# A change to a kernel

A Trainium2 kernel in raw Bass for eight cores. Each change is traced through the code before it is run; then its result is given, and at the end why.

## The inputs

From the reference program:

~~~python
D_MODEL = 1024
BATCH = 1
SEQ = 1024
DEPTH = 1
MIX_WIDTH = D_MODEL
GLA_WIDTH = MIX_WIDTH // 2
GLA_HEADS = 4
GLA_DV = GLA_WIDTH // GLA_HEADS
GLA_DK = GLA_DV // 2
GLA_GATE_RANK = 16
GLA_GATE_NORMALIZER = 16.0
GLA_CHUNK = 64
SB_WIDTH = MIX_WIDTH - GLA_WIDTH
SB_HEAD_DIM = 64
SB_HEADS = SB_WIDTH // SB_HEAD_DIM
SB_BLOCK = 128
MEM_LEN = 256
MEM_HEADS = 4
MEM_HEAD_DIM = D_MODEL // MEM_HEADS
D_FF = -(-8 * D_MODEL // (3 * 256)) * 256
RMS_EPS = 1e-6
GLA_QK_W = GLA_HEADS * GLA_DK
GLA_V_W = GLA_HEADS * GLA_DV
IN_SIZES = (GLA_QK_W, GLA_QK_W, GLA_V_W, GLA_V_W, GLA_GATE_RANK, SB_WIDTH, SB_WIDTH, SB_WIDTH)
D_IN = sum(IN_SIZES)
kernel_name = "hybrid_gla_stickbreaking_memxattn_swiglu"
_drawn_inputs = setup_inputs
def setup_inputs(seed: int = 0) -> dict:
    key = jax.random.key(seed)
    ks = jax.random.split(key, 24)
    f32 = jnp.float32
    def w(k, shape, fan_in):
        return jax.random.normal(k, (DEPTH,) + shape, f32) * (fan_in ** -0.5)
    def gain(k, n):
        return 1.0 + 0.01 * jax.random.normal(k, (DEPTH, n), f32)
    return {
        "x": jax.random.normal(ks[0], (BATCH, SEQ, D_MODEL), f32),
        "mem": jax.random.normal(ks[1], (BATCH, MEM_LEN, D_MODEL), f32),
        "mix_norm_w": gain(ks[2], D_MODEL),
        "w_in": w(ks[3], (D_MODEL, D_IN), D_MODEL),
        "w_gk_up": w(ks[4], (GLA_GATE_RANK, GLA_QK_W), GLA_GATE_RANK),
        "b_gk": 0.1 * jax.random.normal(ks[5], (DEPTH, GLA_QK_W), f32),
        "gla_norm_w": gain(ks[6], GLA_DV),
        "sb_norm_w": gain(ks[7], SB_HEAD_DIM),
        "w_out": w(ks[8], (MIX_WIDTH, D_MODEL), MIX_WIDTH),
        "xattn_norm_w": gain(ks[9], D_MODEL),
        "mem_norm_w": gain(ks[10], D_MODEL),
        "w_mq": w(ks[11], (D_MODEL, D_MODEL), D_MODEL),
        "w_mkv": w(ks[12], (D_MODEL, 2 * D_MODEL), D_MODEL),
        "mq_norm_w": gain(ks[13], MEM_HEAD_DIM),
        "mk_norm_w": gain(ks[14], MEM_HEAD_DIM),
        "w_mo": w(ks[15], (D_MODEL, D_MODEL), D_MODEL),
        "ffn_norm_w": gain(ks[16], D_MODEL),
        "w_gate_up": w(ks[17], (D_MODEL, 2 * D_FF), D_MODEL),
        "w_down": w(ks[18], (D_FF, D_MODEL), D_FF),
    }
def setup_inputs(seed=0):
    import zlib
    import numpy as np
    out = dict(_drawn_inputs(seed))
    spreads = {}
    factors = {'mix_norm_w': 4.708,
     'b_gk': 3.433,
     'gla_norm_w': 8.0,
     'sb_norm_w': 8.0,
     'xattn_norm_w': 8.0,
     'mem_norm_w': 8.0,
     'mq_norm_w': 8.0,
     'mk_norm_w': 8.0,
     'ffn_norm_w': 8.0}
    for name, (base, spread) in spreads.items():
        noise = np.random.default_rng([zlib.crc32(name.encode()), seed]).standard_normal(out[name].shape)
        drawn = base * np.exp(spread * noise) if base else spread * noise
        out[name] = __import__('jax').numpy.asarray(drawn.astype(out[name].dtype))
    for name, factor in factors.items():
        out[name] = (out[name] * factor).astype(out[name].dtype)
    return out
~~~

## The kernel

This version passes the check below. Parts that the changes do not touch are left out, as marked.

~~~python
from contextlib import ExitStack
import concourse.bass as bass
from concourse import mybir
ACT = mybir.ActivationFunctionType
ALU = mybir.AluOpType
AX = mybir.AxisListType
F32 = mybir.dt.float32
F32R = mybir.dt.float32r
BF16 = mybir.dt.bfloat16
CORES = 8
P = 128
SEQ = 1024
D = 1024
KT = D // P
TT = SEQ // P
HALF = 512
MEM = 256
# ... lines 18 to 24 left out
SBH, SBD = 8, 64
UNITS = 2 * SBH
CHUNK = 256
NCH = DFF // CHUNK
PRIOR = SEQ - P
# ... lines 30 to 33 left out
PANELS = [("vs", 4), ("gg", 4), ("qs", 4), ("qg", 2), ("vg", 4), ("ks", 4), ("mk0", 4), ("mk1", 4), ("mv0", 4),
          ("wo0", 4), ("wo1", 4), ("mq0", 4), ("mq1", 4), ("mv1", 4), ("mo0", 4), ("mo1", 4)]
for _c in range(NCH):
    PANELS.append((f"gu{_c}", 4))
    if _c >= 2:
        PANELS.append((f"dn{_c - 2}", 2))
# ... lines 40 to 46 left out
FIRST, PIECES = piece_table()
COUNT = dict(PANELS)
def piece_of(name, j):
    if name in ("gu0", "gu1"):
        return FIRST["gu0"] + j // 2 * 4 + (name == "gu1") * 2 + j % 2
# ... lines 52 to 79 stand in the diff
HI_COUNT = [HI_ON[:p + 1].count(HI_ON[p]) for p in range(PIECES)]
LO_COUNT = [LO_ON[:p + 1].count(LO_ON[p]) for p in range(PIECES)]
OUT_PARTS = [(0, 0, HALF), (1, HALF, HALF + CHUNK), (1, HALF + CHUNK, 2 * HALF)]
GROUPS = [(f"kg{_t}", (7, 6, 0, 1, 2, 3, 4, 5)[_t]) for _t in range(TT)]
GROUPS += [("vs0", 7), ("vs1", 6), ("vs2", 0), ("lrT0", 4), ("lrT1", 5), ("rb0", 2), ("rb1", 3),
# ... lines 85 to 87 left out
for _g in range(8):
    GROUPS.append((f"ks{_g}", (2, 3, 0, 4, 2, 3, 0, 1)[_g]))
    if _g == 2:
        GROUPS.append(("S", 1))
# ... lines 92 to 95 left out
GROUPS += [(f"z{u}", (2, 0)[u % 2]) for u in range(UNITS)] + [(f"aT{u}", 3 + u % 2) for u in range(UNITS)]
GROUPS += [("o0", 1), ("o1", 5), ("osum0", 2), ("osum1", 2)]
GROUPS += [(f"mem{g}", 6 + g % 2) for g in range(6)]
GROUPS += [("mixT0", 0), ("wo0", 2), ("wo1", 3), ("x2T0", 0), ("kh0", 6), ("kh1", 7), ("kh2", 4), ("kh3", 5),
           ("x2T1", 1), ("mq0", 2), ("mq1", 3), ("qT0", 6), ("mem6", 4), ("qT1", 7), ("sc0", 0), ("sc1", 1), ("mem7", 5),
           ("pT0", 2), ("pT1", 3), ("ov0", 6), ("ov1", 7), ("mo0", 2), ("mo1", 3), ("x3T0", 0), ("x3T1", 1)]
GROUPS += [(f"gu{c}", 4 + c % 3) for c in range(NCH)] + [(f"hT{c}", c % 2) for c in range(NCH)] + [("dn0", 2), ("dn1", 3)]
# ... lines 103 to 109 left out
def last_uses():
    ends = {"vs": f"vs{TT - 1}", "vg": "S", "ks": "ks7", "mk0": "mem1", "mk1": "mem3", "mv0": "mem5", "mv1": "mem7"}
    group, count, n = {}, {}, 0
    order = sorted((piece_of(name, j), name, j) for name, pieces in PANELS for j in range(pieces))
# ... lines 114 to 122 left out
class Steps:
    def __init__(self, eng, sem):
        self.eng, self.sem, self.done = eng, sem, 0
    def mark(self, ins):
        ins.then_inc(self.sem, 1)
        self.done += 1
        return self.done
    def settle(self, upto=None):
        self.eng.wait_ge(self.sem, upto or self.done)
def build(nc, io):
    with ExitStack() as ctx:
        BASE = 16512
        def at(name, kb, shape, dt=F32):
            return nc.alloc_sbuf_tensor_at(name, shape, dt, offset=BASE + int(kb * 1024))
        def sem(name):
            return ctx.enter_context(nc.semaphore(name))
        raw = [at(f"raw{s}", kb, [P, 1024]) for s, kb in enumerate(RAW_AT)]
        wlo = [at(f"wlo{s}", kb, [P, 1024], F32R) for s, kb in enumerate(RAW_AT)]
        whi = [at(f"whi{s}", kb, [P, 1024], F32R) for s, kb in enumerate(HI_AT)]
        X = 68
        xhi = at("xhi", X, [P, KT, SEQ], F32R)
        xraw = at("xraw", X + 32, [P, KT, SEQ])
        xlo = at("xlo", X + 32, [P, KT, SEQ], F32R)
        XN = 132
        xn = [at(f"xn{s}", XN + 4 * s, [P, D]) for s in range(4)]
        xthi = [at(f"xthi{s}", XN + 8 + 4 * s, [P, D], F32R) for s in range(2)]
        xtlo = [at(f"xtlo{s}", XN + 4 * s, [P, D], F32R) for s in range(2)]
        ks = at("ks", XN, [P, 4, SEQ])
        G = 148
        kgt = at("kgt", G, [P, TT, 256])
        pre = at("pre", G + 8, [P, 2, SEQ])
        gt = at("gt", G + 16, [P, 2, SEQ])
# ... lines 155 to 157 left out
        lrt = at("lrt", G + 20, [3 * RANK, SEQ], F32R)
# ... lines 159 to 168 left out
        mraw = at("mraw", G + 8, [P, KT, MEM])
        mlo = at("mlo", G + 8, [P, KT, MEM], F32R)
        mhi = at("mhi", G + 16, [P, KT, MEM], F32R)
        kraw = at("kraw", G, [P, 2, D])
        V = 172
        vs = at("vs", V, [P, TT, 512])
        kgraw = at("kgraw", V, [P, KT, KG])
        kglo = at("kglo", V, [P, KT, KG], F32R)
        kghi = at("kghi", V + 8.5, [P, KT, KG], F32R)
        diag = at("diag", V + 17.5, [P, TT, P])
        xres = at("xres", V, [P, D])
        q_sb = at("q_sb", V + 4, [P, D])
# ... lines 181 to 187 stand in the diff
        qtok = at("qtok", 195, [P, 768])
        kgT = at("kgT", 197, [P, 2, P])
        wgu = at("wgu", 195, [3 * RANK, 256])
        wgu_split = at("wgu_split", 196, [3 * RANK, 256], F32R)
# ... lines 192 to 208 stand in the diff
        hidlo = [at(f"hidlo{i}", 190 + i, [P, 2, P], F32R) for i in range(2)]
        C = 204.125
        ident = at("ident", C, [P, P])
        ones = at("ones", C + 0.5, [P, P])
        gmask = at("gmask", C + 1, [P, P])
# ... lines 214 to 219 left out
        kss, kln, krs = small[:, 44:52], small[:, 52:60], small[:, 60:68]
# ... lines 221 to 225 left out
        ps_all = ctx.enter_context(nc.psum_tensor("ps_all", [P, 8, HALF], F32))
# ... lines 227 to 230 left out
        raw_landed = [sem(f"raw_landed{s}") for s in range(len(RAW_AT))]
        hi_made = {e: sem(f"hi_made_{e}") for e in ("act", "dve")}
        lo_made = {e: sem(f"lo_made_{e}") for e in ("dve",)}
        w_used = sem("w_used")
# ... lines 235 to 247 left out
        mem_hi, mem_lo, kcomb_ready, kr_ready, kn_ready = (sem(n) for n in ("mem_hi", "mem_lo", "kcomb_ready", "kr_ready", "kn_ready"))
# ... lines 249 to 256 left out
        def wait_full(eng, name):
            b, n = BANK[name]
            eng.wait_ge(bank_full[b], n + 1)
        def wait_evacuated(eng, name):
            b, n = BANK[name]
            eng.wait_ge(bank_free[b], n + 1)
        def wait_bank(eng, name):
            b, n = BANK[name]
            if n:
                eng.wait_ge(bank_free[b], n)
# ... lines 267 to 270 left out
        def w_hi_of(p):
            return whi[HI_SLOT[p][0]]
        def w_lo_of(p):
            return wlo[RAW_SLOT[p][0]]
        def landed(eng, p):
            s = RAW_SLOT[p][0]
            nth = sum(RAW_SLOT[q][0] == s for q in range(p + 1))
            eng.wait_ge(raw_landed[s], 16 * nth)
        def wait_used(eng, p):
            if p in USED_GROUP:
                wait_full(eng, USED_GROUP[p])
            else:
                eng.wait_ge(w_used, USED_COUNT[p])
# ... lines 284 to 289 stand in the diff
        def turned_group(which, n):
            return f"ov{n}" if which == "ov" else f"{which}T{n}"
        def column_parts(k):
            return [slice(0, HALF), slice(HALF, SEQ)] if k == 0 else [slice(0, SEQ)]
        block = ctx.enter_context(nc.Block())
        @block.sync
        def _(sp):
            def piece(p):
                s, before = RAW_SLOT[p]
                if before >= 0:
                    wait_used(sp, before)
                sp.dma_start(raw[s][:], io["weights"][p]).then_inc(raw_landed[s], 16)
            def pieces(a, b):
                for p in range(a, b):
                    piece(p)
# ... lines 305 to 314 left out
            for k in range(KT):
                for n, c in enumerate(column_parts(k)):
# ... lines 317 to 322 left out
            pieces(FIRST["vs"], FIRST["vs"] + 4)
            for t in range(TT):
                tile(t, io["x_n"][t])
            pieces(FIRST["gg"], 13)
            for t in range(2):
                tile(TT + t, io["mem_n"][t])
            pieces(13, FIRST["ks"])
            for t in range(2):
                earlier_tile(t)
            pieces(FIRST["ks"], FIRST["ks"] + 4)
            for t in range(2, TT - 1):
                earlier_tile(t)
# ... lines 335 to 344 stand in the diff
            sp.wait_ge(out_landed, 16 * len(OUT_PARTS))
        @block.gpsimd
        def _(pool):
            st = Steps(pool, pool_step)
            pool.memset(ones[:], 1.0).then_inc(ones_ready, 1)
            for t, v in ((ident, 0.0), (gmask, 1.0), (negm, MASKED)):
                st.mark(pool.memset(t[:], v))
            st.settle()
# ... lines 353 to 355 left out
            st.mark(select(ident, ALU.not_equal, 1.0))
            st.mark(select(gmask, ALU.is_ge, 0.0))
            st.mark(select(negm, ALU.is_ge, 0.0))
            st.settle()
            st.mark(pool.tensor_copy(ident_b[:], ident[:]))
# ... lines 361 to 365 left out
        def _(pe):
            def three(dst, s_hi, s_lo, m_hi, m_lo, first, last):
                pe.matmul(dst, s_hi, m_hi, start=first, stop=False, skip_group_check=True)
                pe.matmul(dst, s_lo, m_hi, start=False, stop=False, skip_group_check=True)
                return pe.matmul(dst, s_hi, m_lo, start=False, stop=last, skip_group_check=True)
# ... lines 371 to 391 left out
            def transposes(group, srcs, wait=True):
                if wait:
                    wait_bank(pe, group)
                for j, src in enumerate(srcs):
# ... lines 396 to 486 left out
            def key_group(g, ks_=range(KT)):
                f, hf = g // 2, g % 2
                for k in ks_:
                    p, s_hi, s_lo = panel_k("ks", k, 2)
                    if k == 0:
                        wait_bank(pe, f"ks{g}")
# ... lines 493 to 498 left out
                    if k == KT - 1:
                        ins.then_inc(full(f"ks{g}"), 1)
# ... lines 501 to 567 left out
            def scores(d):
                pr, hf = d // 2, d % 2
                units, c = (2 * d, 2 * d + 1), slice(hf * HALF, (hf + 1) * HALF)
                if d == 0:
                    wait_evacuated(pe, "qsT")
                wait_evacuated(pe, f"ks{d}")
                for u in units:
                    wait_bank(pe, f"z{u}")
                for r, u in enumerate(units):
                    rows = slice(SBD * r, SBD * r + SBD)
                    ins = pe.matmul(bank(f"z{u}"), qsT[rows, pr, :], ks[rows, pr, c], start=True, stop=hf == 1, skip_group_check=True)
                    if hf == 1:
                        ins.then_inc(full(f"z{u}"), 1)
                if hf == 0:
                    for u in units:
                        pe.matmul(bank(f"z{u}")[:, 0:P], ident_b[:], negm_b[:], start=False, stop=True,
                                  skip_group_check=True).then_inc(full(f"z{u}"), 1)
            def turned(d):
                for u in (2 * d, 2 * d + 1):
                    pe.wait_ge(sb_att, u + 1)
                    transposes(f"aT{u}", [att[u % 4][:, j * P:(j + 1) * P] for j in range(4)])
            def values(d):
                pr, hf = d // 2, d % 2
                o = f"o{pr // 2}"
                if d % 4 == 0:
                    wait_bank(pe, o)
                if d == 0:
                    for t in range(6, TT):
                        wait_evacuated(pe, f"vs{t}")
                for u in (2 * d, 2 * d + 1):
                    wait_evacuated(pe, f"aT{u}")
                for j in range(4):
                    for r in range(2):
                        h = 2 * pr + r
                        ins = pe.matmul(bank(o)[SBD * r:SBD * r + SBD, pr % 2 * P:(pr % 2 + 1) * P],
                                        vs[:, 4 * hf + j, h * SBD:(h + 1) * SBD], attT[r][:, j, :], start=d % 4 == 0 and j == 0,
                                        stop=hf == 1 and j == 3, skip_group_check=True)
                ins.then_inc(full(o) if d % 4 == 3 else sb_av, 1)
            def output_sums(n):
                pe.wait_ge(blocks_ready, 1)
                pe.wait_ge(o_sq, n + 1)
                wait_bank(pe, f"osum{n}")
                pe.matmul(bank(f"osum{n}")[:, 0:2 * P], ones[:], osq[:, 2 * P * n:2 * P * (n + 1)], start=True,
                          stop=True).then_inc(full(f"osum{n}"), 1)
            def memory_group(g, ks_=range(KT)):
                name = ("mk0", "mk1", "mv0", "mv1")[g // 2]
# ... lines 614 to 618 left out
                token_group(name, f"mem{g}", bank(f"mem{g}"), lambda k: mhi[:, k, tk], lambda k: mlo[:, k, tk], wait_k=mem_ready,
                            last_use=g % 2 == 1, ks_=ks_)
            def memory_steps(a, b):
                for n in range(a, b):
                    memory_group(n // KT, [n % KT])
            done = 0
            def more_memory(n):
                nonlocal done
# ... lines 627 to 648 stand in the diff
                        if k % 2 == 0:
                            pe.wait_ge(o_hi, (k - 4) // 2 + 1)
                            pe.wait_ge(o_lo, (k - 4) // 2 + 1)
                    elif k % 4 == 0:
                        pe.wait_ge(hT_hi, HT_HALF[which] + k // 4 + 1)
# ... lines 654 to 658 left out
            def token_out(name, which, buf, ks_=range(KT)):
                token_group(name, name, bank(name), lambda k: hT[buf][0][:, k, :], lambda k: hT[buf][1][:, k, :], wait_k=ht_ready(which), ks_=ks_)
            token_out("wo0", "mix", "a")
            token_out("wo1", "mix", "a", range(0, 4))
            wait_evacuated(pe, "wo0")
            transposes("x2T0", [xres[:, k * P:(k + 1) * P] for k in range(4)])
            token_out("wo1", "mix", "a", range(4, 8))
            pe.wait_ge(kn_ready, 2)
            for q in range(4):
                g = f"kh{q}"
                transposes(g, [kraw[:, n, (2 * q + k) * P:(2 * q + k + 1) * P] for k in range(2) for n in range(2)])
            wait_evacuated(pe, "wo1")
            transposes("x2T1", [xres[:, k * P:(k + 1) * P] for k in range(4, 8)])
            token_out("mq0", "x2", "b")
            token_out("mq1", "x2", "b")
# ... lines 674 to 677 left out
            for n in range(2):
# ... lines 679 to 682 left out
                for h in range(2 * n, 2 * n + 2):
                    for f in range(2):
                        ins = pe.matmul(bank(f"sc{n}")[:, (h % 2) * MEM:(h % 2 + 1) * MEM], qT[:, 2 * h + f, :], khat[:, 2 * h + f, :],
# ... lines 686 to 691 left out
            for n in range(2):
                for g in range(4 + 2 * n, 6 + 2 * n):
                    wait_evacuated(pe, f"mem{g}")
                wait_evacuated(pe, f"pT{n}")
                wait_bank(pe, f"ov{n}")
                for k in range(4 * n, 4 * n + 4):
                    for m in range(2):
                        ins = pe.matmul(bank(f"ov{n}")[:, (k % 4) * P:(k % 4 + 1) * P], vmem[:, m, k * P:(k + 1) * P],
                                        probt[:, 2 * (k // 2) + m, :], start=m == 0, stop=m == 1, skip_group_check=True)
# ... lines 701 to 703 left out
            wait_evacuated(pe, "mo0")
            transposes("x3T0", [xres[:, k * P:(k + 1) * P] for k in range(4)])
            token_out("mo1", "ov", "a", range(4, 8))
            def down(c):
                pe.wait_ge(f_hi, c + 1)
                wait_evacuated(pe, f"hT{c}")
                last = c == NCH - 1
# ... lines 711 to 735 left out
        def _(act):
            st = Steps(act, act_step)
            def high(name, first=0, count=None):
                for j in range(first, COUNT[name] if count is None else first + count):
                    p = piece_of(name, j)
                    if HI_ON[p] == "act":
                        landed(act, p)
                        may_write_hi(act, p)
                        act.activation(w_hi_of(p)[:], raw[RAW_SLOT[p][0]][:], ACT.Identity).then_inc(hi_made["act"], 1)
            def squares(a, b):
                for t in range(a, b):
                    act.wait_ge(xn_landed[t % 4], 16 * (t // 4 + 1))
                    act.activation(xn[t % 4][:], xn[t % 4][:], ACT.Square, accum_out=ssq[:, t:t + 1]).then_inc(xn_squared, 1)
            def inverse_root(dst, ln, src, scale, ready):
                st.mark(act.activation(ln, src, ACT.Ln, bias=EPS, scale=scale))
                st.settle()
                act.activation(dst, ln, ACT.Exp, scale=-0.5).then_inc(ready, 1)
# ... lines 753 to 771 left out
            def value_tile(t):
                wait_full(act, f"vs{t}")
                act.activation(vs[:, t, :], bank(f"vs{t}"), ACT.Identity, scale=rstd[:, t:t + 1]).then_inc(freed(f"vs{t}"), 1)
# ... lines 775 to 778 left out
            for hf in range(2):
                wait_full(act, f"lrT{hf}")
                act.activation(lrt[:, hf * HALF:(hf + 1) * HALF], bank(f"lrT{hf}")[0:3 * RANK, :], ACT.Copy).then_inc(freed(f"lrT{hf}"), 1)
            for hf in range(2):
                wait_full(act, f"rb{hf}")
                act.activation(rb[:, hf * HALF:(hf + 1) * HALF], bank(f"rb{hf}"), ACT.Copy).then_inc(freed(f"rb{hf}"), 1)
# ... lines 785 to 823 left out
            inverse_root(rstd[:, TT:TT + 2], lnv[:, TT:TT + 2], ssq[:, TT:TT + 2], 1.0 / D, rstd_ready)
# ... lines 825 to 827 left out
            high("vg")
# ... lines 829 to 833 left out
            high("ks")
# ... lines 835 to 844 left out
            high("mk0")
            for h in range(GH):
                wait_full(act, f"go{h % 2}")
                n = st.mark(act.activation(gsq[:, h, :], bank(f"go{h % 2}")[:, h // 2 * GDV:(h // 2 + 1) * GDV], ACT.Square,
                                           accum_out=gss[:, h:h + 1]))
            st.settle(n)
            inverse_root(grs, gln, gss, 1.0 / GDV, gr_ready)
# ... lines 852 to 854 left out
            def memory_out(g):
                wait_full(act, f"mem{g}")
                dst = (kraw if g < 4 else vmem)[:, g % 2, (g // 2 % 2) * HALF:(g // 2 % 2 + 1) * HALF]
                if g == 0:
                    wait_full(act, "go1")
                act.activation(dst, bank(f"mem{g}"), ACT.Identity, scale=rstd[:, TT + g % 2:TT + g % 2 + 1]).then_inc(freed(f"mem{g}"), 1)
            def break_terms(u):
# ... lines 862 to 864 left out
                act.activation(brk[u % 2][:], bank(f"z{u}"), ACT.Sigmoid, scale=-1.0).then_inc(sb_brk, 1)
# ... lines 866 to 868 left out
            def wait_values(eng, d):
                if d % 4 == 3:
                    wait_full(eng, f"o{d // 4}")
                else:
                    eng.wait_ge(sb_av, d + 1 - d // 4)
            def weights_turned(u):
                wait_full(act, f"aT{u}")
                if u >= 2:
# ... lines 877 to 885 stand in the diff
                    i, kk = 4 * n + h, kraw[:, n, h * 256:(h + 1) * 256]
                    ins = act.activation(kk, kk, ACT.Identity, scale=krs[:, i:i + 1])
                ins.then_inc(kn_ready, 1)
            def turned_high(which, n):
                buf, g, c = "a" if which in ("mix", "ov") else "b", turned_group(which, n), slice(4 * n, 4 * n + 4)
                if buf == "a":
                    wait_full(act, g)
                    scale = wcols[:, WC_GLA:WC_GLA + 1] if which == "mix" else 1.0
                    ins = act.activation(hT[buf][0][:, c, :], bank(g).rearrange("p (k c) -> p k c", k=4), ACT.Identity, scale=scale)
                else:
                    wait_evacuated(act, g)
                    ins = act.activation(hT[buf][0][:, c, :], hT32[buf][:, c, :], ACT.Identity)
                ins.then_inc(hT_hi, 1)
            def outputs_squared(n):
                wait_full(act, f"o{n}")
                act.activation(osq[:, 2 * P * n:2 * P * (n + 1)], bank(f"o{n}")[:, 0:2 * P], ACT.Square).then_inc(o_sq, 1)
            def outputs_root(n):
                c, g = slice(2 * P * n, 2 * P * (n + 1)), f"osum{n}"
                wait_full(act, g)
                act.activation(ors[:, c], bank(g)[:, 0:2 * P], ACT.Ln, bias=EPS, scale=1.0 / SBD).then_inc(freed(g), 1)
                wait_evacuated(act, g)
                act.activation(ors[:, c], ors[:, c], ACT.Exp, scale=-0.5).then_inc(o_r, 1)
            def outputs_high(n):
                wait_evacuated(act, f"o{n}")
                act.activation(hT["a"][0][:, 4 + 2 * n:6 + 2 * n, :].rearrange("p k t -> p (k t)"), ors[:, 2 * P * n:2 * P * (n + 1)],
                               ACT.Identity, scale=wcols[:, WC_SB:WC_SB + 1]).then_inc(o_hi, 1)
            act.preload_act_table_set("sigmoid_and_others")
            for d in range(UNITS // 2):
                break_terms(2 * d)
                break_terms(2 * d + 1)
# ... lines 916 to 957 stand in the diff
            sum_of_squares(1, x2s, x2_sq)
            turned_high("x2", 1)
            high("mq1", 0, 2)
            act.wait_ge(x2_ss, 1)
            inverse_root(r2, x2ln, x2s[:, 2:3], 1.0 / D, r2_ready)
            high("mv1", 0, 2)
            for q in range(4):
                wait_full(act, f"kh{q}")
                act.wait_ge(kcomb_ready, 1)
                for k in range(2):
                    ins = act.activation(khat[:, 2 * q + k, :], bank(f"kh{q}")[:, k * MEM:(k + 1) * MEM], ACT.Identity, scale=kcomb[:, k:k + 1])
                ins.then_inc(freed(f"kh{q}"), 1)
            for h in range(4):
                wait_evacuated(act, f"mq{h // 2}")
                act.activation(qT[:, 2 * h:2 * h + 2, :].rearrange("p a b -> p (a b)"), q_sb[:, h * 256:(h + 1) * 256], ACT.Square,
                               accum_out=qss[:, h:h + 1]).then_inc(q_sq, 1)
            act.wait_ge(rq_arg, 1)
            inverse_root(qln, qln, qss, 1.0 / 256, rq_ln)
# ... lines 976 to 978 left out
            high("mo0")
            for n in range(2):
                act.wait_ge(nb_ready, n + 1)
                for h in range(2 * n, 2 * n + 2):
                    ins = act.activation(prob[:, h, :], bank(f"sc{n}")[:, (h % 2) * MEM:(h % 2 + 1) * MEM], ACT.Exp, bias=nb[:, h:h + 1],
                                         scale=rq[:, h:h + 1], accum_out=den[:, h:h + 1])
                    if h % 2:
                        ins.then_inc(freed(f"sc{n}"), 1)
            for n in range(2):
                if n:
                    memory_out(6)
                    memory_out(7)
                wait_full(act, f"pT{n}")
                act.activation(probt[:, 4 * n:4 * n + 4, :].rearrange("p k t -> p (k t)"), bank(f"pT{n}"), ACT.Copy).then_inc(freed(f"pT{n}"), 1)
            high("mo1", 0, 1)
            turned_high("ov", 0)
            turned_high("ov", 1)
            high("mo1", 1)
            high("gu0", 0, 2)
            high("gu1", 0, 1)
            wait_evacuated(act, "mo0")
            act.wait_ge(x2_sq, 2)
            sum_of_squares(0, x3s, x3_sq)
            high("gu1", 1, 1)
            turned_high("x3", 0)
            high("gu0", 2)
# ... lines 1005 to 1007 left out
            high("gu1", 2, 1)
# ... lines 1009 to 1020 left out
            def hidden_high(c):
                wait_full(act, f"hT{c}")
                if c >= 2:
                    wait_used(act, FIRST[f"dn{c - 2}"] + 1)
                act.activation(hidhi[c % 2][:].rearrange("p f t -> p (f t)"), bank(f"hT{c}")[:, 0:CHUNK], ACT.Identity).then_inc(f_hi, 1)
# ... lines 1026 to 1036 left out
        def _(dve):
            st = Steps(dve, dve_step)
            def low(name, first=0, count=None):
                for j in range(first, COUNT[name] if count is None else first + count):
                    p = piece_of(name, j)
                    if HI_ON[p] == "dve":
                        landed(dve, p)
                        may_write_hi(dve, p)
                        dve.tensor_copy(w_hi_of(p)[:], raw[RAW_SLOT[p][0]][:]).then_inc(hi_made["dve"], 1)
                    if LO_ON[p] == "dve":
                        dve.wait_ge(hi_made[HI_ON[p]], HI_COUNT[p])
                        dve.tensor_tensor(w_lo_of(p)[:], raw[RAW_SLOT[p][0]][:], w_hi_of(p)[:].bitcast(F32),
                                          ALU.subtract).then_inc(lo_made["dve"], 1)
            dve.wait_ge(wcols_landed, 16)
            for k in range(KT):
                dve.wait_ge(kgw_hi, k + 1)
                dve.tensor_tensor(kglo[:, k, :], kgraw[:, k, :], kghi[:, k, :].bitcast(F32), ALU.subtract).then_inc(kgw_lo, 1)
                for n, c in enumerate(column_parts(k)):
                    dve.wait_ge(x_hi, k + n + (k > 0) + 1)
                    dve.scalar_tensor_tensor(out=xlo[:, k, c], in0=xraw[:, k, c], scalar=wcols[:, WC_MIX + k:WC_MIX + k + 1],
                                             in1=xhi[:, k, c].bitcast(F32), op0=ALU.mult, op1=ALU.subtract).then_inc(x_lo, 1)
# ... lines 1058 to 1081 left out
            dve.tensor_scalar(rstd8, rstd[:, 0:1], GDK ** -0.5, None, ALU.mult).then_inc(diag_ready, 1)
            st.mark(dve.tensor_tensor(rstd_sq, rstd[:, 0:TT], rstd[:, 0:TT], ALU.mult))
            dve.tensor_scalar(kgt[:, 0, :], kgt[:, 0, :], rstd[:, 0:1], None, ALU.mult).then_inc(own_keys, 1)
# ... lines 1085 to 1090 left out
            for f in range(2):
                ins = dve.tensor_tensor_scan(out=gt[:, f, 1:PRIOR], data0=pre[:, f, P:SEQ - 1], data1=pre[:, f, P:SEQ - 1],
                                             initial=0.0, op0=ALU.add, op1=ALU.bypass)
# ... lines 1094 to 1098 left out
            def decayed(t):
                g, tile = f"kT{t // 2}", kgt[:, t + 1, :]
                wait_full(dve, g)
                dve.scalar_tensor_tensor(out=tile, in0=tile, scalar=rstd_sq[:, t + 1:t + 2], in1=bank(g)[:, (t % 2) * 256:(t % 2 + 1) * 256],
                                         op0=ALU.mult, op1=ALU.mult).then_inc(kt_made, 1)
            def decayed_low(t):
                wait_full(dve, "kT3")
                dve.wait_ge(kt_hi, t + 1)
                ins = dve.tensor_tensor(ktoklo[:, t, :], kgt[:, t + 1, :], ktokhi[:, t, :].bitcast(F32), ALU.subtract)
# ... lines 1108 to 1130 left out
            def key_tile(g):
                f, c = g // 2, slice((g % 2) * HALF, (g % 2 + 1) * HALF)
                wait_full(dve, f"ks{g}")
                dve.tensor_tensor(ks[:, f, c], bank(f"ks{g}"), rb[:, c], ALU.mult).then_inc(freed(f"ks{g}"), 1)
# ... lines 1135 to 1153 left out
                    ins = dve.tensor_copy(state[rows, pr, :], bank("S")[rows, pr * 256 + r * P:pr * 256 + (r + 1) * P])
# ... lines 1155 to 1157 left out
            st.mark(dve.tensor_tensor(kx[:], cex.unsqueeze(2).to_broadcast([P, 2, NSUB, P]),
                                      ref.unsqueeze(3).to_broadcast([P, 2, NSUB, P]), ALU.subtract))
            st.mark(dve.tensor_tensor(qx[:, 0].rearrange("p a (s j) -> p a s j", j=SUB), ref.unsqueeze(3).to_broadcast([P, 2, NSUB, SUB]),
                                      cex.rearrange("p a (s j) -> p a s j", j=SUB), ALU.subtract))
            st.mark(dve.tensor_tensor(qx[:, 1], csum[:, :, P:P + 1].to_broadcast([P, 2, P]), cex, ALU.subtract))
            st.mark(dve.memset(qx[:, 2], 0.0))
            st.settle()
# ... lines 1165 to 1167 left out
            dve.tensor_tensor(kx[:], kx[:], kgT[:].unsqueeze(2).to_broadcast([P, 2, NSUB, P]), ALU.mult)
            dve.tensor_tensor(qx[:, 0:2], qx[:, 0:2], qgT[:].unsqueeze(1).to_broadcast([P, 2, 2, P]), ALU.mult).then_inc(gm_ready, 1)
            key_tile(3)
            key_tile(4)
            low("mk0", 0, 2)
            for r in range(2):
                wait_full(dve, f"ga{r}")
                dve.tensor_tensor(at_sb[:, r], bank(f"ga{r}")[:, 0:2 * P].rearrange("p (a i) -> p a i", a=2),
                                  gmask[:].unsqueeze(1).to_broadcast([P, 2, P]), ALU.mult).then_inc(freed(f"ga{r}"), 1)
            low("mk0", 2)
            key_tile(5)
            dve.wait_ge(gr_ready, 1)
            for h in (0, 2, 1, 3):
                g = gout[:, h * GDV:(h + 1) * GDV]
                ins = dve.scalar_tensor_tensor(out=g, in0=bank(f"go{h % 2}")[:, h // 2 * GDV:(h // 2 + 1) * GDV], scalar=grs[:, h:h + 1],
                                               in1=g, op0=ALU.mult, op1=ALU.mult)
# ... lines 1184 to 1186 left out
            for k in range(KT):
                dve.wait_ge(mem_hi, k + 1)
                dve.scalar_tensor_tensor(out=mlo[:, k, :], in0=mraw[:, k, :], scalar=wcols[:, WC_MEM + k:WC_MEM + k + 1],
                                         in1=mhi[:, k, :].bitcast(F32), op0=ALU.mult, op1=ALU.subtract).then_inc(mem_lo, 1)
            st.mark(dve.tensor_tensor(kcomb, wcols[:, WC_MQ:WC_MQ + 2], wcols[:, WC_MK:WC_MK + 2], ALU.mult))
            st.settle()
            dve.tensor_scalar(kcomb, kcomb, 1.0 / 16, None, ALU.mult).then_inc(kcomb_ready, 1)
            key_tile(6)
            key_tile(7)
            scanned = {}
            def break_weight(u):
                left = stick[u % 2][:, u // 2 % 2 * HALF:(u // 2 % 2 + 1) * HALF]
                st.settle(scanned[u])
                wait_evacuated(dve, f"z{u}")
                dve.tensor_tensor(att[u % 4][:], att[u % 4][:], left, ALU.mult).then_inc(sb_att, 1)
            for s in stick:
                st.mark(dve.memset(s[:, 0:1], 1.0))
            st.settle()
# ... lines 1205 to 1223 stand in the diff
                dst, src = hT32[buf][:, 4 * n:4 * n + 4, :], bank(g)
                scale_columns(dst, src, (WC_XA if which == "x2" else WC_FFN) + 4 * n, 4, P).then_inc(freed(g), 1)
            def turned_low(which, n):
                buf = "a" if which in ("mix", "ov") else "b"
                dve.wait_ge(hT_hi, HT_HALF[which] + n + 1)
                c = slice(4 * n, 4 * n + 4)
                dst, high_part = hT[buf][1][:, c, :], hT[buf][0][:, c, :].bitcast(F32)
                if buf == "a":
# ... lines 1232 to 1234 left out
                    if which == "mix":
                        ins = dve.scalar_tensor_tensor(out=dst, in0=src, scalar=wcols[:, WC_GLA:WC_GLA + 1], in1=high_part, op0=ALU.mult,
                                                       op1=ALU.subtract)
                    else:
                        ins = dve.tensor_tensor(dst, src, high_part, ALU.subtract)
                    ins.then_inc(freed(g), 1)
                else:
                    dve.tensor_tensor(dst, hT32[buf][:, c, :], high_part, ALU.subtract).then_inc(hT_lo, 1)
            def outputs_scaled(n):
                c = slice(2 * P * n, 2 * P * (n + 1))
                dve.wait_ge(o_r, n + 1)
                dve.tensor_tensor(ors[:, c], bank(f"o{n}")[:, 0:2 * P], ors[:, c], ALU.mult).then_inc(freed(f"o{n}"), 1)
            def outputs_low(n):
                k = slice(4 + 2 * n, 6 + 2 * n)
                dve.wait_ge(o_hi, n + 1)
                dve.scalar_tensor_tensor(out=hT["a"][1][:, k, :].rearrange("p k t -> p (k t)"), in0=ors[:, 2 * P * n:2 * P * (n + 1)],
                                         scalar=wcols[:, WC_SB:WC_SB + 1],
# ... lines 1252 to 1263 stand in the diff
                dve.tensor_tensor(xres[:, c], xres[:, c], bank(group), ALU.add).then_inc(freed(group), 1)
            dve.wait_ge(xres_landed, 16)
            residual("wo0", 0)
            low("mq0", 0, 1)
            turned_scaled("x2", 0)
            turned_low("x2", 0)
            residual("wo1", 1)
            low("mq0", 1, 1)
# ... lines 1272 to 1275 left out
            low("mq0", 2)
            low("mq1")
            low("mv1", 0, 2)
            dve.wait_ge(r2_ready, 1)
            st.mark(dve.tensor_tensor(r2sq, r2, r2, ALU.mult))
            for n in range(2):
                wait_full(dve, f"mq{n}")
                dve.tensor_copy(q_sb[:, n * HALF:(n + 1) * HALF], bank(f"mq{n}")).then_inc(freed(f"mq{n}"), 1)
            low("mv1", 2, 1)
            dve.wait_ge(q_sq, 4)
            st.settle()
            dve.tensor_scalar(qss, qss, r2sq, None, ALU.mult).then_inc(rq_arg, 1)
            low("mv1", 3)
            dve.wait_ge(rq_ln, 1)
            dve.tensor_scalar(rq, qln, r2, None, ALU.mult).then_inc(rq_ready, 1)
            low("mo0", 0, 3)
            dve.wait_ge(rq_ready, 1)
            for n in range(2):
                wait_full(dve, f"sc{n}")
                h = slice(2 * n, 2 * n + 2)
                st.mark(dve.tensor_reduce(mx[:, h], bank(f"sc{n}").rearrange("p (h m) -> p h m", h=2), AX.X, ALU.max))
                st.settle()
                dve.scalar_tensor_tensor(out=nb[:, h], in0=mx[:, h], scalar=-1.0, in1=rq[:, h], op0=ALU.mult, op1=ALU.mult).then_inc(nb_ready, 1)
            wait_evacuated(dve, "sc0")
            wait_evacuated(dve, "sc1")
            st.mark(dve.reciprocal(rden, den))
            st.settle()
            for n in range(2):
                h = slice(2 * n, 2 * n + 2)
                dve.tensor_tensor(prob[:, h, :], prob[:, h, :], rden[:, h].unsqueeze(2).to_broadcast([P, 2, MEM]), ALU.mult).then_inc(p_ready, 1)
            low("mo0", 3)
            low("mo1", 0, 1)
            turned_low("ov", 0)
            turned_low("ov", 1)
            low("mo1", 1)
            residual("mo0", 0)
            low("gu0", 0, 2)
# ... lines 1313 to 1324 left out
            def hidden(c):
                dve.wait_ge(f_gate, c + 1)
                wait_full(dve, f"gu{c}")
                if c >= 2:
                    wait_full(dve, f"hT{c - 2}")
                dve.scalar_tensor_tensor(out=hid[c % 2][:], in0=bank(f"gu{c}")[:, CHUNK:2 * CHUNK], scalar=r3, in1=sgate[c % 2][:],
                                         op0=ALU.mult, op1=ALU.mult).then_inc(freed(f"gu{c}"), 1)
            def hidden_low(c):
                dve.wait_ge(f_hi, c + 1)
                dve.tensor_tensor(hidlo[c % 2][:].rearrange("p f t -> p (f t)"), bank(f"hT{c}")[:, 0:CHUNK],
                                  hidhi[c % 2][:].rearrange("p f t -> p (f t)").bitcast(F32), ALU.subtract).then_inc(freed(f"hT{c}"), 1)
# ... lines 1336 to 1349 left out
def lay_out(inputs):
# ... lines 1351 to 1381 left out
    mem = rows(inputs["mem"])
# ... lines 1383 to 1389 left out
    for core in range(CORES):
# ... lines 1391 to 1407 left out
~~~

## The check

Each version is built for the chip and then run in the instruction-level simulator with its race detector on. The run must end, and the outputs must be finite and agree with the reference within bounds. A version can fail by a data race, a semaphore race, a deadlock, NaN or inf, wrong values, a read of memory that it has not written, or a refusal by the build. The simulator fills memory that was never written with NaN and refuses most reads of bytes that still belong to an earlier tile. The race detector takes semaphore waits and drains, with what follows from them, as order. Queue order serves between TensorE's matmuls and transposes, except in the row-tile case below; on another engine it does not order a compute instruction's write after an earlier compute instruction's read, whatever the distance. It also counts as data races, when nothing orders them, two engines on one PSUM bank and 32-partition quadrant, reads included; two matmuls from different row tiles of one tiling mode into one bank and quadrant; and two Pool instructions in which different Q7 cores both read or both write the same 16 partitions, the cores being counted from each operand's start partition. A wait on an engine's compute instruction covers its earlier compute instructions. Most reads of SBUF or PSUM bytes last written under another tensor's name are refused, padding included.

## Change 1, to the kernel above

~~~diff
--- before.py
+++ after.py
@@ -52,28 +52,30 @@
     return FIRST[name] + j
 def released(p):
     return (FIRST["vg"] - 1, 1, p) if p < FIRST["vs"] + 4 else (p, 0, p)
-def slots(n, extensions):
+def slots(n, extensions, only):
     free = [((-1, 0, -1), s) for s in range(n)]
     for after, more in extensions:
         free += [(released(after), n + m) for m in range(more)]
         n += more
     out = []
     for p in range(PIECES):
-        before, s = min(free)
+        before, s = min(f for f in free if f[1] not in only or p in only[f[1]])
         free.remove((before, s))
         out.append((s, before[2]))
         free.append((released(p), s))
     return out
-EXT = [(FIRST["ks"] + 3, 2, 1), (FIRST["wo0"], 4, 2), (FIRST["mo0"], 6, 4)]
-RAW_AT = [0 + 4 * s for s in range(9)] + [120, 124] + [68 + 4 * s for s in range(4)] + [148 + 4 * s for s in range(6)]
-HI_AT = [36 + 4 * s for s in range(8)] + [128] + [84, 88] + [96 + 4 * s for s in range(4)]
-RAW_SLOT = slots(9, [(a, r) for a, r, _ in EXT])
-HI_SLOT = slots(8, [(a, h) for a, _, h in EXT])
+KEYS_DONE = FIRST["ks"] + 3
+EXT = [(KEYS_DONE, 6, 4), (FIRST["wo0"], 4, 2), (FIRST["mo0"], 6, 4)]
+WO0, WO = range(FIRST["wo0"], FIRST["wo0"] + 4), range(FIRST["wo0"], FIRST["wo1"] + 4)
+RAW_AT = [0 + 4 * s for s in range(9)] + [120, 124, 92, 192, 104, 108] + [68 + 4 * s for s in range(4)] + [148 + 4 * s for s in range(6)]
+HI_AT = [36 + 4 * s for s in range(8)] + [128, 200.125, 96, 100] + [84, 88] + [96, 100, 132, 136]
+RAW_SLOT = slots(9, [(a, r) for a, r, _ in EXT], {13: WO0, 14: WO0})
+HI_SLOT = slots(8, [(a, h) for a, _, h in EXT], {10: WO, 11: WO})
 def split_engines():
     hi, lo = [], []
     for name, count in PANELS:
         for j in range(count):
-            hi.append("dve" if name == "mv0" or name in ("vs", "mq1", "mv1") and j >= 2 else "act")
+            hi.append("dve" if name == "mv0" and j < 2 or name in ("vs", "mq1", "mv1") and j >= 2 else "act")
             lo.append("dve")
     return hi, lo
 HI_ON, LO_ON = split_engines()
@@ -181,7 +183,8 @@
         qT = at("qT", V + 8, [P, KT, P])
         prob = at("prob", V + 12, [P, 4, MEM])
         qsT = at("qsT", 188, [P, 4, P])
-        ors = at("ors", 197, [P, 4 * P])
+        osq = at("osq", 196, [P, 4 * P])
+        ors = at("ors", 198, [P, 4 * P])
         gout = at("gout", 190, [P, 512])
         vgo = at("vgo", 192, [P, 512])
         qgT = at("qgT", 194, [P, 2, P])
@@ -192,17 +195,16 @@
         state = at("state", 198, [P, 2, P])
         csum = at("csum", 199, [P, 2, P + 1])
         rb = at("rb", 200.125, [P, SEQ])
-        probt = at("probt", XN, [P, 8, P])
-        hT = {"b": [at(f"hTb_{n}", XN + 4 + 4 * i, [P, KT, P], F32R) for i, n in enumerate(("hi", "lo"))],
+        probt = at("probt", XN + 8, [P, 8, P])
+        hT = {"b": [at(f"hTb_{n}", X + 36 + 4 * i, [P, KT, P], F32R) for i, n in enumerate(("hi", "lo"))],
               "a": [at(f"hTa_{n}", X + 44 + 4 * i, [P, KT, P], F32R) for i, n in enumerate(("hi", "lo"))]}
-        hT32 = {"b": at("hTb_32", XN + 8, [P, KT, P])}
+        hT32 = {"b": at("hTb_32", X + 40, [P, KT, P])}
         att = [at(f"att{i}", X + 2 * i, [P, HALF]) for i in range(4)]
         brk = [at(f"brk{i}", X + 8 + 2 * i, [P, HALF]) for i in range(2)]
-        stick = [at(f"stick{i}", X + 12 + 4.25 * i, [P, SEQ + 1]) for i in range(2)]
-        attT = [at(f"attT{i}", X + 20.5 + 2 * i, [P, 4, P]) for i in range(2)]
-        osq = at("osq", X + 25, [P, 4 * P])
+        stick = [at(f"stick{i}", X + 12 + 4 * i, [P, SEQ]) for i in range(2)]
+        attT = [at(f"attT{i}", X + 20 + 2 * i, [P, 4, P]) for i in range(2)]
         khat = at("khat", X + 28, [P, KT, MEM])
-        vmem = at("vmem", X + 36, [P, 2, D])
+        vmem = at("vmem", XN, [P, 2, D])
         sgate = [at(f"sgate{i}", XN + 12 + i, [P, CHUNK]) for i in range(2)]
         hid = [at(f"hid{i}", XN + 14 + i, [P, CHUNK]) for i in range(2)]
         hidhi = [at(f"hidhi{i}", 188 + i, [P, 2, P], F32R) for i in range(2)]
@@ -284,6 +286,8 @@
         def may_write_hi(eng, p):
             if HI_SLOT[p][1] >= 0:
                 wait_used(eng, HI_SLOT[p][1])
+            if HI_SLOT[p][1] == KEYS_DONE:
+                wait_evacuated(eng, "ks7")
         def down_split_in(c):
             return {NCH - 2: [NCH - 3, NCH - 2], NCH - 1: [NCH - 1], NCH: []}.get(c, [c - 1])
         HT_HALF = {"mix": 0, "x2": 1, "ov": 3, "x3": 5}
@@ -335,10 +339,11 @@
             pieces(FIRST["mk0"], FIRST["mk1"])
             wait_full(sp, "go1")
             sp.dma_start(mraw[:], io["mem_t"]).then_inc(mem_landed, 16)
-            pieces(FIRST["mk1"], FIRST["mq0"])
+            early = [p for p in range(FIRST["mq0"], FIRST["mq1"]) if RAW_SLOT[p][1] <= FIRST["mv0"] + 1]
+            pieces(FIRST["mk1"], FIRST["mq0"] + len(early))
             wait_full(sp, "o1")
             sp.dma_start(xres[:], io["x_n"][0]).then_inc(xres_landed, 16)
-            pieces(FIRST["mq0"], PIECES)
+            pieces(FIRST["mq0"] + len(early), PIECES)
             for i, (_, a, b) in enumerate(OUT_PARTS):
                 sp.wait_ge(out_ready, i + 1)
                 sp.dma_start(io["out"][:, a:b], xres[:, a:b]).then_inc(out_landed, 16)
@@ -627,22 +632,23 @@
                 memory_steps(done, done + n)
                 done += n
             more_memory(2)
-            for d in range(UNITS // 2 + 1):
-                if d < UNITS // 2:
-                    scores(d)
-                more_memory((7, 3, 3, 3, 3, 3, 3, 3, 1)[d])
-                if d == UNITS // 2:
-                    output_sums(0)
+            for d in range(UNITS // 2):
+                scores(d)
+                more_memory(3 if d else 7)
                 if d:
                     turned(d - 1)
-                    more_memory((0, 2, 2, 2, 2, 2, 2, 2, 2)[d])
+                    more_memory(2)
                     values(d - 1)
+            output_sums(0)
             wait_evacuated(pe, "go0")
             wait_evacuated(pe, "go1")
             transposes("mixT0", [gout[:, j * P:(j + 1) * P] for j in range(4)])
             more_memory(1)
+            turned(UNITS // 2 - 1)
+            more_memory(2)
+            values(UNITS // 2 - 1)
+            more_memory(6 * KT - done)
             output_sums(1)
-            more_memory(6 * KT - done)
             def ht_ready(which):
                 def wait(k):
                     if which == "mix" and k >= 4:
@@ -877,9 +883,11 @@
                     wait_values(act, u // 2 - 1)
                 act.activation(attT[u % 2][:].rearrange("p j q -> p (j q)"), bank(f"aT{u}"), ACT.Copy).then_inc(freed(f"aT{u}"), 1)
             def key_squares(n):
+                for g in (n, n + 2):
+                    wait_evacuated(act, f"mem{g}")
                 for h in range(4):
                     i = 4 * n + h
-                    done = st.mark(act.activation(khat[:, i, :], kraw[:, n, h * 256:(h + 1) * 256], ACT.Square, accum_out=kss[:, i:i + 1]))
+                    done = st.mark(act.activation(ors[:, 0:256], kraw[:, n, h * 256:(h + 1) * 256], ACT.Square, accum_out=kss[:, i:i + 1]))
                 return done
             def keys_scaled(n):
                 for h in range(4):
@@ -916,42 +924,44 @@
                 if d:
                     weights_turned(2 * d - 2)
                     weights_turned(2 * d - 1)
-                if d in (1, 2, 4, 6):
-                    memory_out((1, 2, 4, 6).index(d))
+                if d in (1, 2, 4, 5, 7):
+                    memory_out((1, 2, 4, 5, 7).index(d))
                 if d < 2:
                     high("mk1", 2 * d, 2)
-                if d >= 6:
-                    high("wo0", 2 * d - 12, 2)
+                if d in (2, 3):
+                    high("mv0", d, 1)
+                    high("wo0", 2 * d - 4, 2)
+                if d in (4, 5):
+                    high("wo1", d - 4, 1)
+                if d == 5:
+                    key_squares(0)
+                if d == 6:
+                    outputs_squared(0)
+                    krs_due = key_squares(1)
             act.preload_act_table_set("natural_log_exp_and_others")
-            outputs_squared(0)
-            for g in range(4):
-                wait_evacuated(act, f"mem{g}")
-            key_squares(0)
+            st.settle(krs_due)
+            inverse_root(krs, kln, kss, 1.0 / 256, kr_ready)
+            outputs_root(0)
+            high("wo1", 2, 1)
             weights_turned(UNITS - 2)
             weights_turned(UNITS - 1)
-            memory_out(4)
-            outputs_root(0)
             turned_high("mix", 0)
+            outputs_high(0)
+            high("wo1", 3, 1)
             outputs_squared(1)
-            outputs_high(0)
+            act.wait_ge(kr_ready, 1)
+            keys_scaled(0)
             outputs_root(1)
-            high("wo1", 0, 1)
             outputs_high(1)
-            last = key_squares(1)
-            st.settle(last)
-            inverse_root(krs, kln, kss, 1.0 / 256, kr_ready)
             memory_out(5)
-            high("wo1", 1)
+            keys_scaled(1)
             high("mq0", 0, 1)
             def sum_of_squares(n, sums, squared):
                 act.activation(osq[:], xres[:, n * HALF:(n + 1) * HALF], ACT.Square,
                                accum_out=sums[:, n:n + 1]).then_inc(squared, 1)
             wait_evacuated(act, "wo0")
             sum_of_squares(0, x2s, x2_sq)
-            act.wait_ge(kr_ready, 1)
-            keys_scaled(0)
             turned_high("x2", 0)
-            keys_scaled(1)
             high("mq0", 1)
             wait_evacuated(act, "wo1")
             act.wait_ge(x2_sq, 1)
@@ -1205,19 +1215,22 @@
             def running_product(u):
                 dve.wait_ge(sb_brk, u + 1)
                 a, run = u // 2 % 2 * HALF, stick[u % 2]
+                n = HALF - 1 if a else HALF
                 before = run[:, a:a + 1] if a else 1.0
-                scanned[u] = st.mark(dve.tensor_tensor_scan(out=run[:, a + 1:a + HALF + 1], data0=brk[u % 2][:], data1=brk[u % 2][:],
-                                                            initial=before, op0=ALU.mult, op1=ALU.bypass))
+                scanned[u] = st.mark(dve.tensor_tensor_scan(out=run[:, a + 1:a + n + 1], data0=brk[u % 2][:, 0:n],
+                                                            data1=brk[u % 2][:, 0:n], initial=before, op0=ALU.mult, op1=ALU.bypass))
             for d in range(UNITS // 2):
                 for u in (2 * d, 2 * d + 1):
                     running_product(u)
                     break_weight(u)
                 if d < 2:
                     low("mk1", 2 * d, 2)
-                if 2 <= d < 6:
-                    low("mv0", d - 2, 1)
-                if d >= 6:
-                    low("wo0", 2 * d - 12, 2)
+                if d in (2, 3):
+                    low("mv0", 2 * d - 4, 2)
+                if d in (4, 5):
+                    low("wo0", 2 * d - 8, 2)
+                if d == 6:
+                    low("wo1", 0, 2)
             def turned_scaled(which, n):
                 buf, g = "b", turned_group(which, n)
                 wait_full(dve, g)
@@ -1252,12 +1265,12 @@
                                          in1=hT["a"][0][:, k, :].rearrange("p k t -> p (k t)").bitcast(F32), op0=ALU.mult,
                                          op1=ALU.subtract).then_inc(o_lo, 1)
             outputs_scaled(0)
+            low("wo1", 2, 1)
             turned_low("mix", 0)
             outputs_low(0)
+            low("wo1", 3, 1)
             outputs_scaled(1)
-            low("wo1", 0, 1)
             outputs_low(1)
-            low("wo1", 1)
             def residual(group, n):
                 wait_full(dve, group)
                 c = slice(n * HALF, (n + 1) * HALF)
~~~

### Trace

1. Hunks in order.
 - `slots` gains `only`. EXT becomes 6/4, 4/2, 6/4. RAW_AT gains 92, 192, 104, 108 and HI_AT gains 200.125, 96, 100. Of mv0, `split_engines` leaves only j<2 on DVE.
 - `osq` moves to 196, `ors` to 198, `probt` to 140, `hTb` to 104/108, `hT32` to 108, `stick` shrinks to SEQ, `attT` moves to 88, `vmem` to 132.
 - `may_write_hi` gains a wait on ks7.
 - SP issues the early mq0 pieces before the o1 wait.
 - The PE loop is reordered around `turned(7)`/`values(7)`.
 - `key_squares` writes `ors` in place of `khat` and waits for evacuations.
 - The Act loop reorders `memory_out`, mv0, wo0, wo1, squares; its tail is reordered.
 - The DVE scan takes 511 columns in the second half; its loop order for mv0, wo0, wo1 changes, as does its tail.

2. Slot counts, taking vs as pieces 0-3 from PANELS (`piece_table` is left out; `piece_of` still gives `FIRST[name] + j`). ks is 18-21, mk0 22-25, mk1 26-29, mv0 30-33, wo0 34-37, wo1 38-41, mq0 42-45.
 - Raw: 30 takes slot 2; 31, 32, 33 take 9, 10, 11 (120, 124, 92); 34 takes 12 (192); 35, 36 take 13, 14 (104, 108); 37 takes 3.
 - High: 30 takes 8 (128), 31 takes 9 (200.125), 32 takes 6, 33 takes 7 (before = 23), 34, 35 take 10, 11.
 - List lengths: raw 9+6+4+6 = 25 and high 8+4+2+4 = 18. Both match the address lists.

3. Does the raw slot at 192 hit `vgo` (192-194) or `qgT` (194-195)? Its first user is piece 34. SP issues that after `wait_full(sp, "go1")`, and go is the product that consumes `vgo`. `qgT` is read by the DVE multiply that increments `gm_ready`. The PE lines for go are left out, so nothing is charged here.

4. Does high slot 9 (200.125-204.125) hit `rb`? Piece 31 has before = 21 = KEYS_DONE, so `wait_evacuated(eng, "ks7")` runs, and ks7 is the last `rb` multiply. `csum` is 1032 bytes from 199 and ends near 200.008. `ident` starts at 204.125. No overlap remains.

5. `vmem` at 132 lies over `ks`. `memory_out(4)` at d=7 writes 132-134, which was ks f=0, read by scores 0 and 1. Act has already waited for z14 and z15, issued later on PE. `memory_out(5)` writes 136-138, which was f=1, read by scores 2 and 3. Ordered.

6. `hTb` at 104-112 lies over raw slots 13 and 14. `only` restricts those to wo0. The first writer, `turned_scaled("x2", 0)`, waits for x2T0, which PE issues after all of wo0. `hT32` on top of the low half is the in-place subtract, as at the old addresses. `khat` at 96-104 is written after kh0 is full, which follows wo1 on PE, so high slots 10 and 11 are finished with.

7. `stick` has 1024 columns. For a=0 the scan writes 1..512. For a=512, n=511 writes 513..1023. The read `left` covers a..a+511, so column 1023 is the last needed and it is written. Scan u overwriting column 512, read by `break_weight(u-2)`, follows `st.settle(scanned[u-1])`, which covers that earlier read.

8. PE memory steps: 2+7 = 9; then 5 a trip for d=1..7 gives 44; +1 = 45; +2 = 47; the last call does 1, for 48. mem2 starts at step 16 in d=2 and needs `memory_out(0)` from Act d=1. mem4 starts at step 32 in d=5 and needs `memory_out(2)` from d=4. mem5 starts at step 40 in d=7 and needs `memory_out(3)` from d=5. None of those Act trips needs a later PE step, so no cycle shows.

9. `early`: pieces 42..45 have before 27, 28, 29, 30, all ≤ 31. All four move ahead of the o1 wait. Piece 45 waits for mv0 piece 30, finished in mem5, which does not depend on xres.

10. Now the shared count `hi_made["act"]`. DVE waits `dve.wait_ge(hi_made[HI_ON[p]], HI_COUNT[p])`, with HI_COUNT the rank of p among Act's pieces in index order. Act pieces: 0, 1 (2), then 4..29 (26), total 28; 30 and 31 are DVE's. So HI_COUNT[32]=29, [33]=30, [34]=31, [35]=32. The rule holds only if Act makes them in index order.

11. Does Act do so? The new loop reads `if d in (2, 3): high("mv0", d, 1)` and then `high("wo0", 2 * d - 4, 2)`. At d=2 it makes mv0 j=2 (piece 32, count 29), then wo0 j=0, 1 (piece 34, count 30; piece 35, count 31). At d=3 it makes mv0 j=3 (piece 33, count 32), then 36 and 37 (33, 34). Piece 33 comes after 34 and 35.

12. The DVE side at d=3: `low("mv0", 2, 2)` handles 32 and 33. For 33 it waits for 30, which piece 34 met in Act's d=2 trip. It then reads `raw[11]` and `whi[7]` and writes `wlo[11]` over the raw bytes. Since HI_ON[33] is "act", DVE does not call `landed` for it either.

13. Does something else order them? At d=3 DVE waits for sb_brk 7 and 8 and z6/z7 evacuated. Act's `break_terms(6)` and `(7)` stand before `weights_turned(4)`, `weights_turned(5)` and `high("mv0", 3, 1)` in its queue. No wait reaches past piece 33's ACTIVATE. So Act's write of `whi[7]` against DVE's read, and Act's read of `raw[11]` against DVE's write of `wlo[11]`, are unordered. DVE has no wait of its own on the DMA into `raw[11]` here either. The Trainium skill's architecture page says engines run in parallel and synchronise only through semaphores; here the semaphore value names another piece.

14. The remaining Act order is wo1 j=0, 1 at d=4, 5, then 2, 3 in the tail, then mq0: index order. DVE-made 30 and 31 are in order. `key_squares` on `ors` (198-200) waits for its mem evacuations and follows the go1 wait in `memory_out(0)`.

15. Weighing: the unordered pair on piece 33 exists on every schedule. If DVE ran first, stale high data or a read of bytes under another name could follow, but the race is what holds on every schedule. The forecast is a data race at mv0's fourth piece.

Verdict before the run: it fails with a data race (chance of passing: 4 in 100).

### Result

The version failed with a data race.

~~~text
RaceCondition: Single-core race (core 0)
READ(whi7_106) without proper synchronization with prior op WRITE(whi7_106) which is Activation instruction #155, but this READ is only synchronized with Activation instructions through #152.
Prior Instruction I-3628 : ACT Activation wait:S[w_used]>=18 out=[dt.float32r@whi7_106_set:[[1024, 128], [1, 1024]]] in=[dt.float32@raw11_60_set:[[1024, 128], [1, 1024]], 0, 1, 0] func=ActivationFunctionType.Identity  update:S[hi_made_act]++1
Current Instruction I-4499 : DVE TensorTensor wait:S[hi_made_act]>=30 out=[dt.float32r@wlo11_85_set:[[1024, 128], [1, 1024]]] in=[dt.float32@raw11_60_set:[[1024, 128], [1, 1024]], dt.float32@whi7_106_set:[[1024, 128], [1, 1024]]] op=AluOpType.subtract  update:S[lo_made_dve]++1
~~~

## Trying a fix

Steps 10 to 13 found it: piece 33 is whi7/raw11; the READ behind hi_made_act>=30 is synchronized with Activation through #152, not with its writer #155. Both Act-made mv0 pieces must precede wo0. Separately, key_squares rewrites its new shared scratch ors unsettled, unlike sum_of_squares, between whose calls x2_sq is awaited.

~~~diff
--- before.py
+++ after.py
@@ -888,4 +888,5 @@
                 for h in range(4):
                     i = 4 * n + h
+                    st.settle()
                     done = st.mark(act.activation(ors[:, 0:256], kraw[:, n, h * 256:(h + 1) * 256], ACT.Square, accum_out=kss[:, i:i + 1]))
                 return done
@@ -930,5 +931,6 @@
                     high("mk1", 2 * d, 2)
                 if d in (2, 3):
-                    high("mv0", d, 1)
+                    if d == 2:
+                        high("mv0", 2, 2)
                     high("wo0", 2 * d - 4, 2)
                 if d in (4, 5):
~~~

Act now makes pieces 32, 33, 34, 35 as counts 29 to 32, so the wait for 30 covers whi7. Piece 33 waits for piece 23, last used at memory step 12, which PE reaches at d=1, so no cycle appears. The settles wait only for earlier Act steps. The remaining risk is a hidden address or wait fault in the moved buffers, several of whose users are left out. Chance of passing: 72 in 100.

The patched version passed the check.

The run confirms that with both of Act's mv0 pieces made at d=2 the check passes; the patched version was not run on a chip. The order edit cures the fault, since the producer now follows the ranks. It gives up spreading the two over trips; computing `HI_COUNT` from issue order could have kept that. The `st.settle()` before each square makes Act wait for its earlier marked steps. No run tested it alone, so its need is not proven.

## Why change 1 failed

A count names a piece only if its engine makes the pieces in the order in which they are ranked. The rule comes from the code: `HI_COUNT` ranks by index, while the wait sees only how many Act has made. Before the change DVE made all of mv0's high parts, so no mv0 piece had a place in Act's count.

A chip would be exposed too: engines are ordered only by semaphores, and this one can be met before piece 33 exists. The size of the error there was not run.

The trace in hindsight. The forecast was right, by the right cause; steps 10 to 13 decided it. Steps 3 and 14 leaned on left-out lines for `vgo`, `qgT` and the old bytes under `ors`. Step 14 did not ask about the eight squares written to one `ors[:, 0:256]`, none of which settles the square before it. The patched version puts a settle before each, so its pass leaves open whether a second fault stood there. The trace named no second fault.

To carry over. When a change moves work between engines or reorders it, and consumers wait on a running count ranked by index, list the producer's pieces in issue order and compare each with its rank.
